# A change to a kernel

A Trainium2 kernel in Tile. Each change is traced through the code before it is run; then its result is given, and at the end why.

## The inputs

From the reference program:

~~~python
D_MODEL = 1024
BATCH = 1
SEQ = 256
DEPTH = 2
CTX_LEN = 256
GRID_W = 64
N_HEADS = 8
Q_LORA = 384
KV_LORA = 256
QK_NOPE = 64
QK_ROPE = 32
V_DIM = 64
QK_DIM = QK_NOPE + QK_ROPE
ROPE_BASE = 10000.0
Q_BLOCK = 128
F_GROUPS = 4
F_GROUP_W = 128
F_WIDTH = F_GROUPS * F_GROUP_W
RNN_WIDTH = 512
RNN_HEADS = 8
RNN_BLOCK = RNN_WIDTH // RNN_HEADS
RNN_CONV = 4
LRU_C = 8.0
D_FF = 2816
FFN_CONV = 3
N_BRANCH = 3
N_MOD = 6
EPS = 1e-6
IN_SIZES = (Q_LORA, KV_LORA, QK_ROPE, F_WIDTH, RNN_WIDTH, RNN_WIDTH, N_BRANCH * D_MODEL)
D_IN = Q_LORA + KV_LORA + QK_ROPE + F_WIDTH + 2 * RNN_WIDTH + N_BRANCH * D_MODEL
kernel_name = 'hybrid_mla_fnet_rglru_prefix_dit'
_drawn_inputs = setup_inputs
def setup_inputs(seed: int = 0) -> dict:
    key = jax.random.key(seed)
    ks = jax.random.split(key, 40)
    f32 = jnp.float32
    L, D = DEPTH, D_MODEL
    def nrm(k, shape, scale):
        return jax.random.normal(k, shape, f32) * scale
    def gain(k, shape):
        return 1.0 + 0.02 * jax.random.normal(k, shape, f32)
    u = jax.random.uniform(ks[20], (L, 2, RNN_WIDTH), f32, 0.9, 0.999)
    s = u ** (1.0 / LRU_C)
    rg_lambda = jnp.log(s) - jnp.log1p(-s)
    return {
        'x': nrm(ks[0], (BATCH, SEQ, D), 1.0),
        'c': nrm(ks[1], (BATCH, D), 1.0),
        'ctx': nrm(ks[2], (BATCH, CTX_LEN, D), 1.0),
        'c_ctx': nrm(ks[3], (D,), 1.0),
        'w_ada': nrm(ks[4], (L, D, N_MOD * D), 0.02),
        'b_ada': nrm(ks[5], (L, N_MOD * D), 0.02),
        'norm_mix': gain(ks[6], (L, D)),
        'norm_ffn': gain(ks[7], (L, D)),
        'w_in': nrm(ks[8], (L, D, D_IN), D ** -0.5),
        'q_norm': gain(ks[9], (L, Q_LORA)),
        'kv_norm': gain(ks[10], (L, KV_LORA)),
        'w_uq': nrm(ks[11], (L, Q_LORA, N_HEADS, QK_DIM), Q_LORA ** -0.5),
        'w_ukv': nrm(ks[12], (L, KV_LORA, N_HEADS, QK_NOPE + V_DIM), KV_LORA ** -0.5),
        'w_o_attn': nrm(ks[13], (L, N_HEADS * V_DIM, D), (N_HEADS * V_DIM) ** -0.5),
        'w_o_fourier': nrm(ks[14], (L, F_WIDTH, D), F_WIDTH ** -0.5),
        'rnn_conv_w': nrm(ks[15], (L, RNN_CONV, RNN_WIDTH), RNN_CONV ** -0.5),
        'rnn_conv_b': nrm(ks[16], (L, RNN_WIDTH), 0.02),
        'rg_w_a': nrm(ks[17], (L, 2, RNN_HEADS, RNN_BLOCK, RNN_BLOCK), RNN_BLOCK ** -0.5),
        'rg_b_a': nrm(ks[18], (L, 2, RNN_WIDTH), 0.02),
        'rg_w_x': nrm(ks[19], (L, 2, RNN_HEADS, RNN_BLOCK, RNN_BLOCK), RNN_BLOCK ** -0.5),
        'rg_b_x': nrm(ks[21], (L, 2, RNN_WIDTH), 0.02),
        'rg_lambda': rg_lambda,
        'w_o_rnn': nrm(ks[22], (L, RNN_WIDTH, D), RNN_WIDTH ** -0.5),
        'w_out': nrm(ks[23], (L, D, D), D ** -0.5),
        'w_up': nrm(ks[24], (L, D, 2 * D_FF), D ** -0.5),
        'ffn_conv_w': nrm(ks[25], (L, FFN_CONV, 2 * D_FF), FFN_CONV ** -0.5),
        'ffn_conv_b': nrm(ks[26], (L, 2 * D_FF), 0.02),
        'w_down': nrm(ks[27], (L, D_FF, D), D_FF ** -0.5),
        'final_norm': gain(ks[28], (D,)),
    }
def setup_inputs(seed=0):
    import zlib
    import numpy as np
    out = dict(_drawn_inputs(seed))
    spreads = {}
    factors = {'norm_mix': 3.616,
     'norm_ffn': 5.232,
     'q_norm': 8.0,
     'kv_norm': 8.0,
     'rg_b_a': 8.0,
     'rg_b_x': 8.0,
     'ffn_conv_b': 5.361,
     'final_norm': 2.696}
    for name, (base, spread) in spreads.items():
        noise = np.random.default_rng([zlib.crc32(name.encode()), seed]).standard_normal(out[name].shape)
        drawn = base * np.exp(spread * noise) if base else spread * noise
        out[name] = __import__('jax').numpy.asarray(drawn.astype(out[name].dtype))
    for name, factor in factors.items():
        out[name] = (out[name] * factor).astype(out[name].dtype)
    return out
~~~

## The kernel

This version passes the check below. Parts that the changes do not touch are left out, as marked.

~~~python
import math
from contextlib import ExitStack, contextmanager
import numpy as np
import concourse.bass as bass
import concourse.tile as tile
from concourse import mybir
from concourse.masks import make_identity
from concourse._compat import with_exitstack
F32 = mybir.dt.float32
F32R = mybir.dt.float32r
AF = mybir.ActivationFunctionType
ALU = mybir.AluOpType
AX = mybir.AxisListType
P = 128
RATE = 0.5
ATT = dict(sc=2, pt=1, mm=3, pv=1)
AHEAD = 1
D = 1024
SEQ = 256
CTX = 256
T = CTX + SEQ
DEPTH = 2
HEADS = 8
QL = 384
KVL = 256
NOPE = 64
ROPE = 32
VD = 64
GRID_W = 64
FG = 4
FW = 512
RNN = 512
DFF = 2816
NF = DFF // P
EPS = 1e-6
SCALE = (NOPE + ROPE) ** -0.5
C_CQ, C_CKV, C_KR, C_UF, C_UR, C_UG, C_GL = 0, 384, 640, 672, 1184, 1696, 2208
def constants():
    inv = (10000.0 ** (-np.arange(8, dtype=np.float32) / np.float32(8))).astype(np.float32)
    pos = np.arange(SEQ)
    row = (pos // GRID_W).astype(np.float32)
    col = (pos % GRID_W).astype(np.float32)
    ang = np.concatenate([row[:, None] * inv, col[:, None] * inv], axis=-1).astype(np.float32)
    c, s = np.cos(ang.astype(np.float64)).T, np.sin(ang.astype(np.float64)).T
    rot = np.zeros((64, T))
    rot[:32, :CTX] = 1.0
    rot[:32, CTX:] = np.concatenate([c, c])
    rot[32:, CTX:] = np.concatenate([-s, s])
    one = np.ones((64, T))
    rope = np.stack([np.concatenate([one, rot]), np.concatenate([rot, one])]).astype(np.float32)
    n = np.arange(SEQ)
    a = 2 * np.pi * ((n[:, None] * n[None, :]) % SEQ) / SEQ
    dft_l = np.concatenate([np.cos(a), np.sin(a)], axis=1) / math.sqrt(SEQ)
    n = np.arange(P)
    a = 2 * np.pi * ((n[:, None] * n[None, :]) % P) / P
    dft_c = np.concatenate([np.cos(a), -np.sin(a)], axis=1) / math.sqrt(P)
    sel = (np.arange(64)[:, None] % 32 == np.arange(P)[None, :] % 32).astype(np.float32)
    return {"rope": rope, "dft_l": dft_l.astype(np.float32), "dft_c": dft_c.astype(np.float32), "sel": sel}
@with_exitstack
def backbone(ctx: ExitStack, tc: tile.TileContext, a: dict, out: bass.AP):
    nc = tc.nc
    const = ctx.enter_context(tc.tile_pool(name="const", bufs=1))
    par = ctx.enter_context(tc.tile_pool(name="par", bufs=2))
    small = ctx.enter_context(tc.tile_pool(name="small", bufs=4))
    wp = ctx.enter_context(tc.tile_pool(name="wp", bufs=3))
    count = [0]
    def nm(s):
        count[0] += 1
        return f"{s}_{count[0]}"
    where = {}
    def slot(s, tag="n", dtype=F32R, w=512):
        pool, bufs = where[tag]
        return pool.tile([P, w], dtype, tag=tag, name=nm(s), bufs=bufs)
    def pair(s, tag, w=512):
        return slot(s + "h", tag, w=w), slot(s + "l", tag, w=w)
    @contextmanager
    def phase(name, **tags):
        with tc.tile_pool(name=nm(name), bufs=1, reuse_waits="tile") as pool:
            was = {t: where.get(t) for t in tags}
            where.update({t: (pool, n) for t, n in tags.items()})
            yield
            where.update(was)
    bank_of = {}
    @contextmanager
    def banks(alias={}, **tags):
        with tc.tile_pool(name=nm("banks"), bufs=1, space=bass.MemoryType.PSUM, reuse_waits="tile") as pool:
            was = dict(bank_of)
            bank_of.update({t: (pool, t, n) for t, n in tags.items()})
            bank_of.update({t: (pool, u, tags[u]) for t, u in alias.items()})
            yield
            bank_of.clear()
            bank_of.update(was)
    def bank(s, tag=None):
        pool, t, n = bank_of[tag or s]
        return pool.tile([P, 512], F32, tag=t, name=nm(s), bufs=n)
    def mm(o, lhsT, rhs, start, stop):
        nc.tensor.matmul(o, lhsT, rhs, start=start, stop=stop)
    def gemm(o, parts):
        n = len(parts)
        for i, (wh, wl, xh, xl) in enumerate(parts):
            mm(o, wh, xh, i == 0, False)
            mm(o, wh, xl, False, False)
            mm(o, wl, xh, False, i == n - 1)
    def copy(eng, out, in_):
        if eng is nc.scalar:
            nc.scalar.copy(out, in_)
        else:
            eng.tensor_copy(out, in_)
    def split(hi, lo, src, lo_eng=None, hi_eng=None):
        copy(hi_eng or nc.scalar, hi, src)
        (lo_eng or nc.vector).tensor_tensor(lo, src, hi, op=ALU.subtract)
    def chunk(src, kt, c, tag="raw"):
        t = slot("raw", tag, F32, 2048)
        v = t[:, : kt * c].rearrange("p (k c) -> p k c", c=c)
        tc.keep_in_program_order(nc.sync.dma_start(v, src))
        return v
    def chain(*gens):
        for g in gens:
            yield from g
    ticks = []
    def load(src, kt, c):
        if ticks:
            ticks[0]()
        return chunk(src.rearrange("(k p) c -> p k c", p=P), kt, c)
    wmode = {"hi": [nc.scalar], "lo": [nc.vector], "n": 0}
    def wunit(kt, c):
        return [
            wp.tile([P, 1024], F32R, tag=t, name=nm(t))[:, : kt * c].rearrange("p (k c) -> p k c", c=c) for t in ("wh", "wl")
        ]
    def wsplit(h, lo, v):
        n = wmode["n"]
        split(h, lo, v, wmode["lo"][n % len(wmode["lo"])], wmode["hi"][n % len(wmode["hi"])])
    def unit(v):
        h, lo = wunit(v.shape[1], v.shape[2])
        wsplit(h, lo, v)
        wmode["n"] += 1
        return h, lo
    def columns(w, c0, c1):
        kt = w.shape[0] // P
        for c in range(c0, c1, 256):
            n = min(256, c1 - c)
            v = load(w[:, c : c + n], kt, n)
            for j in range(0, n, P):
                yield unit(v[:, :, j : j + P])
    def run(main, side=None, every=1):
        while True:
            left = side is not None and next(side, True) is None
            for _ in range(every):
                if next(main, True) is not None and not left:
                    return
    def zip_steps(*gens):
        for g in gens:
            yield from g
    ctx.enter_context(phase("all", h=16, n=3, s=2, acc=1, raw=3))
    ctx.enter_context(banks(e=1))
    ident = const.tile([P, P], F32, tag="ident", name="ident")
    make_identity(nc, ident)
    ones = const.tile([P, P], F32, tag="ones", name="ones")
    nc.gpsimd.memset(ones, 1.0)
    eps = const.tile([P, 1], F32, tag="eps", name="eps")
# ... lines 161 to 166 left out
    cvec = const.tile([P, 8, 32], F32, tag="cvec", name="cvec")
    nc.gpsimd.memset(cvec, 0.0)
    nc.scalar.activation(cvec[:, :, 0:2], pc[:, 0:16].rearrange("p (s k) -> p k s", s=2), AF.Silu)
    xr = [const.tile([P, T], F32, tag=f"xr{j}", name=f"xr{j}") for j in range(8)]
    def load_tokens():
        toks = [chunk(a[n][0].rearrange("(k p) c -> p k c", p=P), 2, D, "first") for n in ("ctx", "x")]
        for j in range(8):
            pt = bank("pt", "lat")
            for tt in range(4):
                nc.tensor.transpose(pt[:, tt * P : (tt + 1) * P], toks[tt // 2][:, tt % 2, j * P : (j + 1) * P], ident)
            copy((nc.vector, nc.scalar)[j % 2], xr[j], pt)
    def load_tables():
        for e in range(2):
            nc.gpsimd.dma_start(rope[e], a["rope"][e])
        nc.gpsimd.dma_start(s32[0], a["sel"])
    rope = [const.tile([P, T], F32, tag=f"rope{e}", name=f"rope{e}") for e in range(2)]
    s32 = []
    sel = const.tile([64, P], F32R, tag="sel", name="sel")
    def params(l, eng, tag="raw", w=2048):
# ... lines 186 to 204 left out
        def fetch(i):
            r = 0
            for name, src, k in packs[i]:
                eng.dma_start(rows4[r : r + k, i, :], src)
                r += k
        def spread_out(i):
            n = sum(g[2] for g in packs[i])
            pp = bank("pp", "e")
            tc.keep_in_program_order(nc.tensor.transpose(pp[:, 0:n], rows4[0:n, i, :], ident[0:n, 0:n]))
            cols = par.tile([P, n], F32, tag=f"cols{i}", name=nm("cols"))
            nc.vector.tensor_copy(cols, pp[:, 0:n])
            r = 0
            for name, src, k in packs[i]:
                col[name] = cols[:, r : r + k]
                r += k
# ... lines 220 to 230 left out
        sm = lambda s: small.tile([P, 8], F32, tag="sp", name=nm(s), bufs=8)
# ... lines 232 to 253 left out
        cpos = par.tile([P, 8], F32, tag="cpos", name=nm("cpos"))
        nc.vector.tensor_scalar(cpos, sp, 8.0, None, op0=ALU.mult)
        cneg = par.tile([P, 8], F32, tag="cneg", name=nm("cneg"))
        nc.vector.tensor_scalar(cneg, sp, -8.0, None, op0=ALU.mult)
        col["cpos"], col["cneg"] = cpos, cneg
        yield
    def ada_steps(l, blk, col, res, tag="raw"):
        pa = bank("pa", "e")
        for k in range(8):
# ... lines 263 to 278 left out
        yield
    def ada_half(l, blk, hf, col, res, tag):
        pa = bank("pa", "lat")[:, 0:256]
        w = a["w_ada"][l][:, blk * 2048 : (blk + 1) * 2048].rearrange("(i q p) (c f) -> p i q c f", p=P, q=2, c=2)
# ... lines 283 to 301 left out
    def spread(steps, rate):
        n = [0.0]
        def tick():
            n[0] += rate
            while n[0] >= 1.0:
                n[0] -= 1.0
                next(steps, None)
        ticks[:] = [tick]
    def emit(steps, n=1 << 30):
        for _ in range(n):
            if next(steps, True):
                return
    def gains(scale, g, fs=(slice(0, 8),), t=None):
        if t is None:
            t = par.tile([P, 2, 8], F32, tag="gain", name=nm("gain"), bufs=2)
        for f in fs:
            gb = g[:, f].unsqueeze(1).to_broadcast([P, 2, f.stop - f.start])
            nc.vector.scalar_tensor_tensor(t[:, :, f], scale[:, :, f], 1.0, gb, op0=ALU.add, op1=ALU.mult)
        return t
    class SumSquares:
        def __init__(self, count, n, apart=1):
            self.summed, self.n, self.terms = count - apart, n, []
        def add(self, i, t, eng=nc.gpsimd, r=None):
            r = r or slice(0, self.n)
            apart = i - self.summed + 1
            if i == 0 or apart <= 0 or len(self.terms) == apart:
                sq = slot("sq", "s" if i else "acc", F32)
                if i == 0 or apart > 0:
                    self.terms.append(sq)
            else:
                sq = self.terms[apart]
            nc.scalar.activation(sq[:, r], t[:, r], AF.Square)
            if i > 0 and apart <= 0:
                eng.tensor_tensor(self.terms[0][:, r], self.terms[0][:, r], sq[:, r], op=ALU.add)
        def inv_rms(self, width, r=None):
# ... lines 337 to 343 left out
            r = small.tile([P, 4], F32, tag="r", name=nm("r"))[:, 0:ntt]
# ... lines 345 to 348 left out
        def inv_rms_rows(self, width, r=None):
            r = self.inv_rms(width, r)
            ntt = r.shape[1]
            rb = bank("rb")[:, 0 : ntt * P]
            for i in range(ntt):
                mm(rb[:, i * P : (i + 1) * P], r[:, i : i + 1].to_broadcast([P, P]), ident, True, True)
            return rb
    def modulate(j, h, r, rb, gain, shift):
        s, f = r.start // CTX, slot("hf", "n", F32)
        g, b = gain[:, s, j : j + 1], shift[:, s, j : j + 1]
        nc.vector.scalar_tensor_tensor(f[:, r], xr[j][:, r], g, rb, op0=ALU.mult, op1=ALU.mult)
        nc.scalar.activation(h[0][:, r], f[:, r], AF.Identity, bias=b)
        nc.vector.scalar_tensor_tensor(h[1][:, r], f[:, r], b, h[0][:, r], op0=ALU.add, op1=ALU.subtract)
    def streams(t0):
        return [slice(s * CTX, (s + 1) * CTX) for s in range(t0 // CTX, 2)]
    def modulated(hs, squares, t0, scale, col, shift, norm="norm_ffn"):
        rbs = []
        def emit_stream(r):
            rbs.append((r, squares.inv_rms_rows(D, slice(r.start - t0, r.stop - t0))))
            if r.stop == T:
                gain = gains(scale, col[norm])
                hs.extend(pair("h", "h") for _ in range(8))
                for r, rb in rbs:
                    for j, h in enumerate(hs):
                        modulate(j, h, r, rb, gain, shift)
        return emit_stream
    def normed(tiles, g, width, n, tag):
        sq = SumSquares(len(tiles), n)
        for i, t in enumerate(tiles):
            sq.add(i, t[:, 0:n], nc.vector)
        rb = sq.inv_rms_rows(width)
        res = []
        for i, t in enumerate(tiles):
            f = slot("nf", "n", F32)
            nc.vector.scalar_tensor_tensor(f[:, 0:n], t[:, 0:n], g[:, i : i + 1], rb, op0=ALU.mult, op1=ALU.mult)
            hi, lo = pair("n", tag, n)
            split(hi, lo, f[:, 0:n])
            res.append((hi, lo))
        return res
    def project(u, xs, r, parts=None, tag="mm"):
        hv, lv = u
        o = bank("proj", tag)[:, 0 : r.stop - r.start]
        for q in parts or [r]:
            oq = o[:, q.start - r.start : q.stop - r.start]
            gemm(oq, [(hv[:, k, :], lv[:, k, :], xs[k][0][:, q], xs[k][1][:, q]) for k in range(len(xs))])
        return o
    ALL = slice(0, T)
    def mixer(l, col, ada_cols, last, h, tiles_of, steps, squares, first, then, open_banks):
        t0 = CTX if last else 0
        W = T - t0
        NS = W // CTX
        X, Y = slice(t0, T), slice(0, W)
        w_in = a["w_in"][l]
        def latents():
            v2 = slot("raw", "raw", F32, 2048)[:, 0:1280].rearrange("p (k c) -> p k c", c=160)
            vs = []
            for half in range(2):
                r = slice(half * 512, (half + 1) * 512)
                vs.append(load(w_in[r, 0:512], 4, 512))
                nc.sync.dma_start(
                    v2[:, 4 * half : 4 * half + 4, :], w_in[r, 512:672].rearrange("(k p) c -> p k c", p=P)
                )
                yield
            parts = ((0, 0, P, ALL), (1, P, P, ALL), (0, P, 64, ALL), (2, 0, P, X), (2, P, P, X), (1, 0, P, X))
            os, us = [], []
            def units(half):
                uh, ul = wunit(4, 192)
                v = v2[:, 4 * half : 4 * half + 4, :]
                for d0, c0, w in ((0, 0, 160), (160, 144, 16), (176, 128, 16)):
                    wsplit(uh[:, :, d0 : d0 + w], ul[:, :, d0 : d0 + w], v[:, :, c0 : c0 + w])
                us[:] = [(uh, ul), unit(vs[half][:, :, 256:512]), unit(vs[half][:, :, 0:256])]
            def partial(half, i):
                ui, c0, m, r = parts[i]
                c = slice(c0, c0 + m)
                qs = streams(0) if l > 0 and half == 0 and r.start == 0 else [r]
                for q in qs:
                    o = os[i][:, q.start - r.start : q.stop - r.start]
                    for k in range(4):
                        (hh, hl), first, end = h[4 * half + k], half == 0 and k == 0 and q is qs[0], half == 1 and k == 3
                        mm(o, us[ui][0][:, k, c], hh[:, q], first, False)
                        mm(o, us[ui][0][:, k, c], hl[:, q], False, False)
                        mm(o, us[ui][1][:, k, c], hh[:, q], False, end)
            def evacuated(i, tag):
                t = slot("lr", tag, F32, parts[i][3].stop - parts[i][3].start)
                copy(nc.scalar, t, os[i])
                return t
            units(0)
            yield
            os[:] = [bank("lat")[0 : p[2], 0 : p[3].stop - p[3].start] for p in parts]
            tiles_of(0)
            yield
            tiles_of(1)
            for i in range(6):
                partial(0, i)
            yield
            units(1)
            for i in range(3):
                partial(1, i)
            ckv = [evacuated(1, "pt"), evacuated(0, "pt")]
            ckvn = normed(ckv, col["kv_norm"], KVL, T, "ckvn")
            for i in range(3, 6):
                partial(1, i)
            kf = slot("kf", "n", F32)
            nc.vector.tensor_tensor(kf[0:64, :], os[2], rope[1][0:64, :], op=ALU.mult)
            krh, krl = pair("kr", "pr")
            split(krh[0:64, :], krl[0:64, :], kf[0:64, :])
            o = bank("krot", "rb")
            mm(o, sel, krh[0:64, :], True, False)
            mm(o, sel, krl[0:64, :], False, True)
            keys = []
            for i in range(nkeys):
                two = []
                for e in range(2):
                    hi, lo = pair("k", "key")
                    r = slice(64, 128) if e == 0 else slice(0, 64)
                    split(hi[r, :], lo[r, :], o[r, :])
                    two.append((hi, lo))
                keys.append(two)
            cq = [evacuated(i, "att") for i in (3, 4, 5)]
            lats.extend((cq, ckvn, keys))
            yield
        def fourier():
            U = []
            for half in range(2):
                v = load(w_in[:, C_UF + half * 256 : C_UF + (half + 1) * 256], 8, 256)
                us = [unit(v[:, 0:4, :]), unit(v[:, 4:8, :])]
                f = slice(half * 256, (half + 1) * 256)
                for i in range(W // P):
                    r = slice(t0 + i * P, t0 + (i + 1) * P)
                    o = bank("uf", "mg")[:, 0:256]
                    gemm(
                        o,
                        [
                            (h[k][0][:, r], h[k][1][:, r], us[k // 4][0][:, k % 4, :], us[k // 4][1][:, k % 4, :])
                            for k in range(8)
                        ],
                    )
                    if half == 0:
                        U.append(pair("U", "U" if last else "M"))
                    split(U[i][0][:, f], U[i][1][:, f], o)
            v = load(a["dft_l"], 2, 512)
            dl = []
            for k in range(2):
                dl.append(pair("dl", "ri"))
                split(*dl[k], v[:, k, :])
            v = load(a["dft_c"], 1, 256)
            dch, dcl = pair("dc", "av")
            split(dch[:, 0:256], dcl[:, 0:256], v[:, 0, :])
            res = []
            for g in range(FG):
                r = slice(g * P, (g + 1) * P)
                hi, lo = pair("f", "br", W)
                for s in range(NS):
                    o = bank("fa", "mg")
                    gemm(o, [(U[2 * s + k][0][:, r], U[2 * s + k][1][:, r], *dl[k]) for k in range(2)])
                    ah, al = slot("ah", "hd"), slot("al", "gw")
                    split(ah, al, o)
                    o = bank("ff", "mg")[:, 0:256]
                    gemm(
                        o,
                        [
                            (dch[:, c], dcl[:, c], ah[:, 2 * c.start : 2 * c.stop], al[:, 2 * c.start : 2 * c.stop])
                            for c in (slice(0, P), slice(P, 2 * P))
                        ],
                    )
                    c = slice(s * CTX, (s + 1) * CTX)
                    split(hi[:, c], lo[:, c], o)
                res.append((hi, lo))
            return res
        def attention(att, cq, ckvn, keys):
            vals, heads, cqn = {}, {}, []
            def values(hf):
                v = load(a["w_ukv"][l].rearrange("d h e -> d (h e)")[:, hf * 512 : (hf + 1) * 512], 2, 512)
                kvh, kvl = wunit(2, 512)
                v4, h4, l4 = [w.rearrange("p k (h e) -> p k h e", e=VD) for w in (v, kvh, kvl)]
                for z in range(2):
                    wsplit(h4[:, :, 4 * z : 4 * z + 4, :], l4[:, :, 4 * z : 4 * z + 4, :], v4[:, :, z::2, :])
                vals[hf] = []
                for tt in range(4):
                    r = slice(tt * P, (tt + 1) * P)
                    o = bank("v", "mm")[:, 0:256]
                    gemm(o, [(ckvn[k][0][:, r], ckvn[k][1][:, r], kvh[:, k, 256:], kvl[:, k, 256:]) for k in range(2)])
                    if tt % 2 == 0:
                        hi, lo = pair("v", "val")
                    c = slice((tt % 2) * 256, (tt % 2 + 1) * 256)
                    split(hi[:, c], lo[:, c], o)
                    vals[hf].append((hi[:, c], lo[:, c]))
                return kvh, kvl
            def nopes(p, kvh, kvl):
                o = bank("kn", "mm")
                c = slice((p % 2) * P, (p % 2 + 1) * P)
                gemm(o, [(kvh[:, k, c], kvl[:, k, c], *ckvn[k]) for k in range(2)])
                kp = keys[p % nkeys]
                split(kp[0][0][0:64, :], kp[0][1][0:64, :], o[0:64, :])
                split(kp[1][0][64:128, :], kp[1][1][64:128, :], o[64:128, :])
            def queries(p):
                v = load(a["w_uq"][l].rearrange("d h e -> d (h e)")[:, p * 192 : (p + 1) * 192], 3, 192)
                qh, ql = wunit(3, 256)
                for d0, c0, w in (
                    (0, 0, 96), (96, 80, 16), (112, 64, 16),
                    (128, 160, 32), (160, 176, 16), (176, 160, 16), (192, 96, 64),
                ):
                    wsplit(qh[:, :, d0 : d0 + w], ql[:, :, d0 : d0 + w], v[:, :, c0 : c0 + w])
                for e in range(2):
                    c = slice(e * P, (e + 1) * P)
                    o = project((qh[:, :, c], ql[:, :, c]), cqn, Y)
                    f = slot("qf", "n", F32)
                    nc.vector.tensor_tensor(f[:, Y], o, rope[e][:, X], op=ALU.mult)
                    hi, lo = pair("q", "q", W)
                    split(hi, lo, f[:, Y], nc.gpsimd)
                    heads[p, e] = (hi, lo)
            def scores(p, e, s):
                nk = T if s == NS - 1 else CTX
                qh, ql = heads[p, e]
                kh, kl = keys[p % nkeys][e]
                probs = []
                for i in range(2):
                    o = bank("sc")[:, 0:nk]
                    r = slice(s * CTX + i * P, s * CTX + (i + 1) * P)
                    gemm(o, [(qh[:, r], ql[:, r], kh[:, 0:nk], kl[:, 0:nk])])
                    mx = small.tile([P, 1], F32, tag="mx", name=nm("mx"))
                    nc.vector.reduce_max(mx, o, axis=AX.X)
                    nmx = small.tile([P, 1], F32, tag="nmx", name=nm("nmx"))
                    nc.vector.tensor_scalar(nmx, mx, -SCALE, None, op0=ALU.mult)
                    pr = slot("pr", "pr", F32)
                    sm = small.tile([P, 1], F32, tag="sm", name=nm("sm"))
                    nc.scalar.activation(pr[:, 0:nk], o, AF.Exp, bias=nmx, scale=SCALE, accum_out=sm)
                    rs = small.tile([P, 1], F32, tag="rs", name=nm("rs"))
                    nc.vector.reciprocal(rs, sm)
                    nc.vector.tensor_scalar(pr[:, 0:nk], pr[:, 0:nk], rs, None, op0=ALU.mult)
                    probs.append(pr)
                return probs, nk // P
            def transposed(probs, nkt):
                pts = []
                for k2 in range(nkt // 2):
                    o = bank("pt")
                    for z in range(2):
                        for i in range(2):
                            kt = 2 * k2 + z
                            c = slice(z * 256 + i * P, z * 256 + (i + 1) * P)
                            nc.tensor.transpose(o[:, c], probs[i][:, kt * P : (kt + 1) * P], ident)
                    hi, lo = pair("pt", "pt")
                    split(hi, lo, o)
                    pts.append((hi, lo))
                return pts, nkt
            pvs = {}
            def weighted(pts, nkt, p, e, s):
                if s == 0:
                    pvs[e] = bank("pv")
                    if e == 0:
                        att.append(pair("at", "att", W))
                dst = pvs[e][0:VD, s * CTX : (s + 1) * CTX]
                cv = slice(((p % 2) * 2 + e) * VD, ((p % 2) * 2 + e + 1) * VD)
                for kt in range(nkt):
                    hi, lo = pts[kt // 2]
                    z = slice((kt % 2) * 256, (kt % 2 + 1) * 256)
                    vh, vl = vals[p // 2][kt]
                    mm(dst, vh[:, cv], hi[:, z], kt == 0, False)
                    mm(dst, vh[:, cv], lo[:, z], False, False)
                    mm(dst, vl[:, cv], hi[:, z], False, kt == nkt - 1)
                if s == NS - 1:
                    r = slice(e * VD, (e + 1) * VD)
                    split(att[p][0][r, :], att[p][1][r, :], pvs[e][0:VD, Y])
                    emit(steps, 1 if last else 2)
            kv = values(0)
            nopes(0, *kv)
            cqn.extend(normed(cq, col["q_norm"], QL, W, "cqn"))
            queries(0)
            items = [(p, e, s) for p in range(4) for e in range(2) for s in range(NS)]
            per = 2 * NS
            sc, tr = {}, {}
            for k in range(len(items) + 2):
                if k < len(items):
                    sc[k] = scores(*items[k])
                if 0 <= k - 1 < len(items):
                    tr[k - 1] = transposed(*sc.pop(k - 1))
                p = k // per + 1
                if k % per == AHEAD and p < 4:
                    if p % 2 == 0:
                        kv = values(p // 2)
                    nopes(p, *kv)
                    queries(p)
                if k >= 2:
                    weighted(*tr.pop(k - 2), *items[k - 2])
                yield
        def recurrent(res):
            cw, cb = col["conv_w"], col["conv_b"]
            def gate_weights(j):
                wh, wl = pair("gw", "gw")
                v = par.tile([P, 4, 64], F32, tag="rg", name=nm("rg"), bufs=1)
                for g, name in enumerate(("rg_w_a", "rg_w_x")):
                    for d in range(2):
                        nc.sync.dma_start(
                            v[:, 2 * g + d, :], a[name][l][d, 2 * j : 2 * j + 2].rearrange("h i o -> (h i) o")
                        )
                nc.gpsimd.memset(wh.bitcast(F32), 0.0)
                nc.gpsimd.memset(wl.bitcast(F32), 0.0)
                h3, l3 = [x.rearrange("p (g o) -> p g o", g=4) for x in (wh, wl)]
                for r in (slice(0, 64), slice(64, 128)):
                    split(h3[r, :, r], l3[r, :, r], v[r], nc.vector, nc.vector)
                return wh, wl
            gw = gate_weights(0)
            for j in range(4):
                wh, wl = gw
                v = slot("raw", "raw", F32, 2048).rearrange("p (z k c) -> p z k c", z=2, c=P)
                for z, c in enumerate((C_UR, C_UG)):
                    c += j * P
                    nc.sync.dma_start(v[:, z], w_in[:, c : c + P].rearrange("(k p) c -> p k c", p=P))
# ... lines 657 to 661 left out
                for k, w in ((1, cw[:, 4 + j : 5 + j]), (0, cw[:, j : j + 1])):
                    d = 2 - k
                    nc.vector.scalar_tensor_tensor(
                        u3[:, :, d:], o3[:, :, : 256 - d], w, u3[:, :, d:], op0=ALU.mult, op1=ALU.add
                    )
                nc.vector.scalar_tensor_tensor(
                    u3[:, :, :255], o3[:, :, 1:], cw[:, 12 + j : 13 + j], u3[:, :, :255], op0=ALU.mult, op1=ALU.add
                )
                ug = slot("gug", "ug", F32, W)
                nc.scalar.activation(ug[:, Y], og, AF.Gelu_apprx_tanh)
                uh, ul = pair("uu", "u")
                split(uh, ul, u)
                rs, gs, av = {}, {}, {}
                for d in range(2):
                    for g, bias, dst in ((0, col["rg_b_a"], rs), (1, col["rg_b_x"], gs)):
                        o = bank("gt", "rc")
                        c = slice((2 * g + d) * P, (2 * g + d + 1) * P)
                        gemm(o, [(wh[:, c], wl[:, c], uh, ul)])
                        dst[d] = slot("ri", "ri", F32)
                        nc.scalar.activation(dst[d], o, AF.Sigmoid, bias=bias[:, 4 * d + j : 4 * d + j + 1])
                if j < 3:
                    gw = gate_weights(j + 1)
                for d in range(2):
                    dj, r, gi = 4 * d + j, rs[d], gs[d]
                    av[d] = slot("av", "av", F32)
                    nc.scalar.activation(av[d], r, AF.Exp, scale=col["cneg"][:, dj : dj + 1])
                    nc.scalar.activation(r, r, AF.Tanh, scale=col["cpos"][:, dj : dj + 1])
                    a2 = slot("a2", "hd", F32)
                    nc.gpsimd.tensor_tensor(a2, av[d], av[d], op=ALU.mult)
                    nc.vector.scalar_tensor_tensor(r, a2, 1.0, r, op0=ALU.add, op1=ALU.mult)
                    nc.gpsimd.tensor_tensor(gi, gi, u, op=ALU.mult)
                for d in range(2):
                    r, gi, ad = rs[d], gs[d], av[d]
                    nc.scalar.activation(r, r, AF.Sqrt)
                    nc.vector.tensor_tensor(gi, gi, r, op=ALU.mult)
                    if d == 0:
                        nc.vector.tensor_tensor_scan(r, ad, gi, 0.0, op0=ALU.mult, op1=ALU.add)
                    else:
                        for q, init in ((slice(0, CTX), 0.0), (slice(CTX, T), r[:, 0:1])):
                            nc.vector.tensor_tensor_scan(
                                r[:, q][:, ::-1], ad[:, q][:, ::-1], gi[:, q][:, ::-1], init, op0=ALU.mult, op1=ALU.add
                            )
                y = slot("y", "hd", F32)
                nc.gpsimd.tensor_tensor(y[:, Y], rs[0][:, X], rs[1][:, X], op=ALU.add)
                nc.vector.tensor_tensor(y[:, Y], y[:, Y], ug[:, Y], op=ALU.mult)
                hi, lo = pair("y", "br", W)
                split(hi, lo, y[:, Y], nc.gpsimd)
                res.append((hi, lo))
                yield
        M, merged = [None] * 8, []
        def merge(b, br, wo, gofs):
            for mp in range(4):
                gu = columns(w_in, gofs + mp * 256, gofs + (mp + 1) * 256)
                sg = []
                for _ in range(2):
                    o = project(next(gu), h, X, None, "mg")
                    g = slot("sg", "M" if b == 0 else "sg", F32, W)
                    nc.scalar.activation(g, o, AF.Sigmoid)
                    sg.append(g)
                wu = unit(load(a[wo][l][:, mp * 256 : (mp + 1) * 256], 4, 256))
                for z in range(2):
                    m = 2 * mp + z
                    c = slice(z * P, (z + 1) * P)
                    o = project((wu[0][:, :, c], wu[1][:, :, c]), br, Y, None, "mg")
                    g = sg[z]
                    nc.vector.tensor_tensor(g, o, g, op=ALU.mult)
                    if b == 0:
                        M[m] = g
                    elif b == 1:
                        nc.gpsimd.tensor_tensor(M[m], M[m], g, op=ALU.add)
                    else:
                        nc.vector.tensor_tensor(M[m], M[m], g, op=ALU.add)
                        hi, lo = slot("mh", "br", w=W), slot("ml", "att", w=W)
                        split(hi, lo, M[m])
                        merged.append((hi, lo))
                yield
        nkeys = 2
        def project_out():
            held = []
            for m, u in enumerate(columns(a["w_out"][l], 0, D)):
                held.append((m, u))
                if m < 6:
                    finish(held, merged, [Y], ada_cols[1][:, :, 0:8], t0, squares)
                elif m == 7:
                    first()
                    finish(held, merged, ranges(t0), ada_cols[1][:, :, 0:8], t0, squares, None, then)
        att, rnn, lats = [], [], []
        lat = latents()
        for _ in range(3):
            next(lat)
            yield
        lat_banks = open_banks()
        for _ in range(2):
            next(lat)
            yield
        with phase("mix", att=8):
            if last:
                tags = dict(key=8, val=4, cqn=6, ckvn=4, q=6, pr=4, pt=8)
            else:
                tags = dict(key=8, val=4, cqn=6, ckvn=4, q=4, pr=4, pt=6)
            with phase("mla", **tags):
                next(lat)
                lat_banks.close()
                with banks(dict(rb="mm"), **ATT):
                    run(attention(att, *lats))
            tags = dict(M=8, br=12, sg=2, gw=2, u=3, ri=4, av=2, hd=2, ug=1)
            if last:
                tags.update(U=4, br=16, gw=4, u=4, ri=7, av=3, hd=4)
            with phase("branch", **tags), banks(dict(rb="rc", out="mg"), mg=3, rc=4):
                four = fourier()
                wmode["hi"] = [nc.vector]
                if last:
                    spread(steps, RATE)
                run(zip_steps(merge(0, four, "w_o_fourier", C_GL + D), merge(1, att, "w_o_attn", C_GL)), recurrent(rnn), 2)
                wmode["hi"] = [nc.scalar]
                run(merge(2, rnn, "w_o_rnn", C_GL + 2 * D))
                emit(steps)
                ticks.clear()
                project_out()
    def residual(m, o, gate, t0, q):
        for r in streams(t0):
            s, y = r.start // CTX, slice(r.start - t0, r.stop - t0)
            if q.start <= y.start < q.stop:
                nc.vector.scalar_tensor_tensor(
                    xr[m][:, r], o[:, y], gate[:, s, m : m + 1], xr[m][:, r], op0=ALU.mult, op1=ALU.add
                )
    def ranges(t0):
        return [slice(r.start - t0, r.stop - t0) for r in streams(t0)]
    def finish(held, xs, qs, gate, t0, squares, also=None, then=None):
        os = [bank("out")[:, 0 : T - t0] for _ in held]
        for q in qs:
            for (m, (uh, ul)), o in zip(held, os):
                gemm(o[:, q], [(uh[:, k, :], ul[:, k, :], xs[k][0][:, q], xs[k][1][:, q]) for k in range(len(xs))])
                residual(m, o, gate, t0, q)
                squares.add(m, xr[m][:, t0:], r=q)
                if also:
                    also(m)
            if then:
                then(slice(q.start + t0, q.stop + t0))
        held.clear()
    def ahead(units, n=1):
        return chain([next(units) for _ in range(n)], units)
    def ffn(l, col, ada_cols, last, h, ups, steps, squares, first, then):
        t0 = CTX if last else 0
        W = T - t0
        X, Y = slice(t0, T), slice(0, W)
# ... lines 808 to 813 left out
        def conv(o, f, name):
            c = slot(name, "c", F32, W)
            nc.scalar.activation(c, o, AF.Identity, scale=fw[1][:, f : f + 1], bias=fb[:, f : f + 1])
            c3, o3 = [x.rearrange("p (s t) -> p s t", t=CTX) for x in (c, o)]
            nc.vector.scalar_tensor_tensor(
                c3[:, :, 1:], o3[:, :, :255], fw[0][:, f : f + 1], c3[:, :, 1:], op0=ALU.mult, op1=ALU.add
            )
            nc.vector.scalar_tensor_tensor(
                c3[:, :, :255], o3[:, :, 1:], fw[2][:, f : f + 1], c3[:, :, :255], op0=ALU.mult, op1=ALU.add
            )
            return c
        def down(k0, k1):
            held, gate = [], ada_cols[2][:, :, 8:16]
            for m in range(8):
                v = load(a["w_down"][l][k0 * P : k1 * P, m * P : (m + 1) * P], k1 - k0, P)
                if k1 == NF:
                    held.append((m, unit(v)))
                    if m < 6:
                        finish(held, gT[k0:k1], [Y], gate, t0, squares, to_tokens if last else None)
                    elif m == 7:
                        if steps:
                            emit(steps)
                            first()
                        finish(held, gT[k0:k1], ranges(t0), gate, t0, squares, to_tokens if last else None, then)
                else:
                    units = []
                    for x in range(0, k1 - k0, 7):
                        y = min(x + 7, k1 - k0)
                        uh, ul = unit(v[:, x:y, :])
                        units += [(uh[:, i, :], ul[:, i, :]) for i in range(y - x)]
                    o = bank("down", "mm")[:, Y]
                    gemm(o, [(*units[k - k0], *gT[k]) for k in range(k0, k1)])
                    residual(m, o, gate, t0, Y)
        with phase("ffn", gT=32, c=8), banks(dict(out="mm"), mm=5, rb=2):
            for i in range(0, NF, 2):
                rs = streams(t0) if i == 0 else None
                us = [conv(project(next(ups), h, X, rs), i + z, "up") for z in range(2)]
                for z in range(2):
                    g = conv(project(next(gts), h, X, rs), NF + i + z, "gate")
                    nc.scalar.activation(g, g, AF.Gelu_apprx_tanh)
                    nc.gpsimd.tensor_tensor(g, g, us[z], op=ALU.mult)
                    hi, lo = pair("gT", "gT", W)
                    split(hi, lo, g)
                    gT.append((hi, lo))
                if i == 12:
# ... lines 859 to 861 left out
    fn = const.tile([P, 8], F32, tag="fn", name="fn")
    ys = []
    def to_tokens(j):
        if not ys:
            ys.extend([slot("y", "h", F32) for _ in range(2)] for _ in range(2))
        f = slot("yf", "n", F32)
        nc.vector.tensor_scalar(f[:, 0:SEQ], xr[j][:, CTX:], fn[:, j : j + 1], None, op0=ALU.mult)
        pt = bank("yt", "rb")
        for i in range(2):
            nc.tensor.transpose(pt[:, i * P : (i + 1) * P], f[:, i * P : (i + 1) * P], ident)
        for i in range(2):
            c = slice((j % 4) * P, (j % 4 + 1) * P)
            copy((nc.vector, nc.scalar)[i], ys[i][j // 4][:, c], pt[:, i * P : (i + 1) * P])
    columns_of = [{} for _ in range(DEPTH)]
    adas = [[par.tile([P, 2, 16], F32, tag=f"ada{b}", name=nm("ada")) for b in range(3)] for _ in range(DEPTH)]
    ada = lambda l, b: ada_steps(l, b, columns_of[l], adas[l][b])
    def latent_banks():
        stack = ExitStack()
        stack.enter_context(banks(lat=6, rb=1))
        return stack
# ... lines 882 to 885 left out
    gain = par.tile([P, 2, 8], F32, tag="gain", name=nm("gain"), bufs=2)
    def first_tiles(half):
        gains(adas[0][0][:, :, 8:16], columns_of[0]["norm_mix"], (slice(4 * half, 4 * half + 4),), gain)
        shift = adas[0][0][:, :, 0:8]
        for j in range(4 * half, 4 * half + 4):
            (hi, lo), n0, hf = h[j], first_n[j], slot("hf", "n", F32)
            for s in range(2):
                q = slice(s * CTX, (s + 1) * CTX)
                g, b = gain[:, s, j : j + 1], shift[:, s, j : j + 1]
                nc.vector.tensor_scalar(hf[:, q], n0[:, q], g, b, op0=ALU.mult, op1=ALU.add)
                nc.scalar.activation(hi[:, q], n0[:, q], AF.Identity, scale=g, bias=b)
            nc.vector.tensor_tensor(lo, hf, hi, op=ALU.subtract)
    def first_up(l):
        ups.append(ahead(columns(a["w_up"][l], 0, DFF)))
    h_ffn, sq_ffn, ups, then = [], SumSquares(8, T, 2), [], []
    mix = mixer(0, columns_of[0], adas[0], False, h, first_tiles, chain(ada(0, 1), ada(0, 2)), sq_ffn, lambda: first_up(0), lambda r: then[0](r), lambda: lat_banks)
# ... lines 902 to 931 left out
    def final_gains():
        rows = slot("fr", "s", F32)[0:8, 0:P]
        nc.gpsimd.dma_start(rows, a["final_norm"].rearrange("(r p) -> r p", p=P))
        yield
        pf = bank("pf", "e")
        tc.keep_in_program_order(nc.tensor.transpose(pf[:, 0:8], rows, ident[0:8, 0:8]))
        nc.vector.tensor_copy(fn, pf[:, 0:8])
        yield
# ... lines 940 to 945 left out
    mix = mixer(
        1, columns_of[1], adas[1], True, h_mix, lambda half: None, steps_mix, sq_ffn,
        lambda: ups1.append(ahead(columns(a["w_up"][1], 0, DFF))), to_ffn, latent_banks,
    )
# ... lines 950 to 961 left out
_INS = [
# ... lines 963 to 966 left out
def kernel(**inputs):
# ... lines 968 to 973 left out
    for n, v in data.items():
        arrays[f"in_{n}_dram"] = v
        aps[n] = nc.dram_tensor(f"in_{n}_dram", v.shape, mybir.dt.from_np(v.dtype), kind="ExternalInput").ap()
    out = nc.dram_tensor("out_0_dram", (1, SEQ, D), F32, kind="ExternalOutput").ap()
# ... lines 978 to 982 left out
~~~

## The check

Each version is built for the chip and then run in the instruction-level simulator with its race detector on. The run must end, and the outputs must be finite and agree with the reference within bounds. A version can fail by a data race, a semaphore race, a deadlock, NaN or inf, wrong values, a read of memory that it has not written, or a refusal by the build. The simulator fills memory that was never written with NaN and refuses most reads of bytes that still belong to an earlier tile. Tile gives a tile its slot at its first write; tiles of one tag take their slots in the order in which the code first writes them, while other ready work may be reordered; a deadlock over slots is found when the kernel is built. The race detector takes semaphore waits and drains, with what follows from them, as order. Queue order serves between TensorE's matmuls and transposes, except in the row-tile case below; on another engine it does not order a compute instruction's write after an earlier compute instruction's read, whatever the distance. It also counts as data races, when nothing orders them, two engines on one PSUM bank and 32-partition quadrant, reads included; two matmuls from different row tiles of one tiling mode into one bank and quadrant; and two Pool instructions in which different Q7 cores both read or both write the same 16 partitions, the cores being counted from each operand's start partition. A wait on an engine's compute instruction covers its earlier compute instructions. Most reads of SBUF or PSUM bytes last written under another tensor's name are refused, padding included.

## Change 1, to the kernel above

~~~diff
--- before.py
+++ after.py
@@ -15,6 +15,8 @@
 RATE = 0.5
 ATT = dict(sc=2, pt=1, mm=3, pv=1)
 AHEAD = 1
+FILL0 = 1
+FILLS = (2, 4, 6)
 D = 1024
 SEQ = 256
 CTX = 256
@@ -26,6 +28,7 @@
 NOPE = 64
 ROPE = 32
 VD = 64
+HALF = SEQ // 2
 GRID_W = 64
 FG = 4
 FW = 512
@@ -50,7 +53,7 @@
     rope = np.stack([np.concatenate([one, rot]), np.concatenate([rot, one])]).astype(np.float32)
     n = np.arange(SEQ)
     a = 2 * np.pi * ((n[:, None] * n[None, :]) % SEQ) / SEQ
-    dft_l = np.concatenate([np.cos(a), np.sin(a)], axis=1) / math.sqrt(SEQ)
+    dft_l = np.concatenate([np.cos(a)[:, : HALF + 1], np.sin(a)[:, 1:HALF]], axis=1) / math.sqrt(SEQ)
     n = np.arange(P)
     a = 2 * np.pi * ((n[:, None] * n[None, :]) % P) / P
     dft_c = np.concatenate([np.cos(a), -np.sin(a)], axis=1) / math.sqrt(P)
@@ -467,15 +470,14 @@
             cq = [evacuated(i, "att") for i in (3, 4, 5)]
             lats.extend((cq, ckvn, keys))
             yield
-        def fourier():
-            U = []
+        def features(U, tag, where):
             for half in range(2):
                 v = load(w_in[:, C_UF + half * 256 : C_UF + (half + 1) * 256], 8, 256)
                 us = [unit(v[:, 0:4, :]), unit(v[:, 4:8, :])]
                 f = slice(half * 256, (half + 1) * 256)
                 for i in range(W // P):
                     r = slice(t0 + i * P, t0 + (i + 1) * P)
-                    o = bank("uf", "mg")[:, 0:256]
+                    o = bank("uf", where)[:, 0:256]
                     gemm(
                         o,
                         [
@@ -484,38 +486,60 @@
                         ],
                     )
                     if half == 0:
-                        U.append(pair("U", "U" if last else "M"))
+                        U.append(pair("U", tag))
                     split(U[i][0][:, f], U[i][1][:, f], o)
-            v = load(a["dft_l"], 2, 512)
+                    yield
+        def fourier(U):
+            v = load(a["dft_l"], 2, SEQ)
             dl = []
             for k in range(2):
-                dl.append(pair("dl", "ri"))
-                split(*dl[k], v[:, k, :])
+                hi, lo = pair("dl", "ri")
+                split(hi[:, 0:SEQ], lo[:, 0:SEQ], v[:, k, :])
+                dl.append((hi[:, 0:SEQ], lo[:, 0:SEQ]))
             v = load(a["dft_c"], 1, 256)
             dch, dcl = pair("dc", "av")
             split(dch[:, 0:256], dcl[:, 0:256], v[:, 0, :])
-            res = []
-            for g in range(FG):
-                r = slice(g * P, (g + 1) * P)
-                hi, lo = pair("f", "br", W)
-                for s in range(NS):
-                    o = bank("fa", "mg")
-                    gemm(o, [(U[2 * s + k][0][:, r], U[2 * s + k][1][:, r], *dl[k]) for k in range(2)])
-                    ah, al = slot("ah", "hd"), slot("al", "gw")
-                    split(ah, al, o)
-                    o = bank("ff", "mg")[:, 0:256]
+            def positions(two):
+                o = bank("fa", "mg")
+                for z, (g, s) in enumerate(two):
+                    r = slice(g * P, (g + 1) * P)
                     gemm(
-                        o,
-                        [
-                            (dch[:, c], dcl[:, c], ah[:, 2 * c.start : 2 * c.stop], al[:, 2 * c.start : 2 * c.stop])
-                            for c in (slice(0, P), slice(P, 2 * P))
-                        ],
+                        o[:, z * SEQ : (z + 1) * SEQ],
+                        [(U[2 * s + k][0][:, r], U[2 * s + k][1][:, r], *dl[k]) for k in range(2)],
                     )
-                    c = slice(s * CTX, (s + 1) * CTX)
-                    split(hi[:, c], lo[:, c], o)
-                res.append((hi, lo))
+                ah, al = slot("ah", "hd"), slot("al", "gw")
+                split(ah, al, o)
+                return ah, al
+            def channels(two, ah, al):
+                o = bank("ff", "mg").rearrange("p (z n) -> p z n", z=2)
+                ah, al = [x.rearrange("p (z n) -> p z n", z=2) for x in (ah, al)]
+                cos, sin = slice(0, P), slice(P, 2 * P)
+                for c, n, t in (
+                    (cos, slice(0, HALF), F32R), (sin, slice(HALF, SEQ), F32R), (cos, slice(HALF, HALF + 1), F32)
+                ):
+                    w, x = [y[:, c].bitcast(t) for y in (dch, dcl)], [y[:, :, n].bitcast(t) for y in (ah, al)]
+                    gemm(o[:, :, n], [(*w, *x)])
+                f2 = slot("ff", "n", F32)
+                f = f2.rearrange("p (z n) -> p z n", z=2)
+                nc.scalar.copy(f[:, :, 0 : HALF + 1], o[:, :, 0 : HALF + 1])
+                nc.vector.tensor_tensor(
+                    f[:, :, SEQ - 1 : HALF : -1], f[:, :, 1:HALF], o[:, :, HALF + 1 :], op=ALU.subtract
+                )
+                nc.vector.tensor_tensor(f[:, :, 1:HALF], f[:, :, 1:HALF], o[:, :, HALF + 1 :], op=ALU.add)
+                for z in range(0, 2, NS):
+                    hi, lo = pair("f", "br", W)
+                    split(hi, lo, f2[:, z * CTX : z * CTX + W], nc.gpsimd)
+                    res.append((hi, lo))
+            res, was = [], None
+            work = [(g, s) for g in range(FG) for s in range(NS)]
+            for i in range(0, len(work), 2):
+                now = (work[i : i + 2], *positions(work[i : i + 2]))
+                if was:
+                    channels(*was)
+                was = now
+            channels(*was)
             return res
-        def attention(att, cq, ckvn, keys):
+        def attention(att, cq, ckvn, keys, fill):
             vals, heads, cqn = {}, {}, []
             def values(hf):
                 v = load(a["w_ukv"][l].rearrange("d h e -> d (h e)")[:, hf * 512 : (hf + 1) * 512], 2, 512)
@@ -610,6 +634,7 @@
                     r = slice(e * VD, (e + 1) * VD)
                     split(att[p][0][r, :], att[p][1][r, :], pvs[e][0:VD, Y])
                     emit(steps, 1 if last else 2)
+            emit(fill, FILL0)
             kv = values(0)
             nopes(0, *kv)
             cqn.extend(normed(cq, col["q_norm"], QL, W, "cqn"))
@@ -628,6 +653,8 @@
                         kv = values(p // 2)
                     nopes(p, *kv)
                     queries(p)
+                if k in FILLS:
+                    next(fill, None)
                 if k >= 2:
                     weighted(*tr.pop(k - 2), *items[k - 2])
                 yield
@@ -754,7 +781,8 @@
         for _ in range(2):
             next(lat)
             yield
-        with phase("mix", att=8):
+        U = []
+        with phase("mix", att=8, **(dict(U=4) if last else {})):
             if last:
                 tags = dict(key=8, val=4, cqn=6, ckvn=4, q=6, pr=4, pt=8)
             else:
@@ -763,12 +791,16 @@
                 next(lat)
                 lat_banks.close()
                 with banks(dict(rb="mm"), **ATT):
-                    run(attention(att, *lats))
+                    fill = features(U, "U", "mm") if last else iter(())
+                    run(attention(att, *lats, fill))
+                    emit(fill)
             tags = dict(M=8, br=12, sg=2, gw=2, u=3, ri=4, av=2, hd=2, ug=1)
             if last:
-                tags.update(U=4, br=16, gw=4, u=4, ri=7, av=3, hd=4)
+                tags.update(br=16, gw=4, u=4, ri=7, av=3, hd=4)
             with phase("branch", **tags), banks(dict(rb="rc", out="mg"), mg=3, rc=4):
-                four = fourier()
+                if not last:
+                    emit(features(U, "M", "mg"))
+                four = fourier(U)
                 wmode["hi"] = [nc.vector]
                 if last:
                     spread(steps, RATE)
~~~

### Trace

1. Hunks, in diff order.
- Constants `FILL0 = 1`, `FILLS = (2, 4, 6)`, `HALF = 128` are new.
- `dft_l` shrinks from [256, 512] to cosine columns 0..128 plus sine columns 1..127, so [256, 256].
- `features(U, tag, where)` is split out of `fourier` and becomes a generator that yields after each `i`. It touches `raw`, `wh`/`wl`, the U tag and a PSUM tag.
- `fourier(U)` is rewritten with `positions` and `channels`, on tags `raw`, `ri`, `av`, `hd`, `gw`, `n`, `br`, `mg`.
- `attention` gains `fill`: `emit(fill, FILL0)` before `values(0)`, and `next(fill, None)` at k in `FILLS`.
- The `mix` phase gets U=4 in the last layer, and `branch` loses it.
- The fill is built on `"mm"` for the last layer and is empty otherwise. The first layer emits `features(U, "M", "mg")` in `branch`.

2. `dft_l`: 129 + 127 = 256 columns. `load(a["dft_l"], 2, SEQ)` gives [128, 2, 256], which matches. `dl` writes and reads only `hi[:, 0:SEQ]`, so no unwritten bytes are read.

3. `positions`: two groups of 256 columns fill one `fa` bank. The second group's start clears the bank's bits only after the first group has issued its last matmul. The Trainium skill says on its PSUM page that a clear removes bits and not data, so the first sum stands. `split(ah, al, o)` reads 512 written columns.

4. `channels`: is column 128 of `o` wrong? `(sin, slice(HALF, SEQ))` first writes sine times the Nyquist cosine there. The third entry, `(cos, slice(HALF, HALF + 1))`, starts a new group and overwrites that column. TensorE writes land in issue order by the same PSUM page. It closes. Its F32 views are of both operands, so the dtypes match.

5. Arithmetic: `f[0..128]` takes the cosine part. `f[:, :, SEQ - 1 : HALF : -1]` covers 255..129, which is 127 elements, against `f[1..127]` and `o[129..255]`. For k = 1, f[255] = E[1] − S[1]; then f[1] = E[1] + S[1]. The minus sign is already in `dft_c`. The subtraction is emitted before the in-place add. Each VectorE instruction has one PSUM input, and the Pool `split` reads and writes SBUF only. Values agree.

6. Pairing: with NS = 2, items (0,0),(0,1) give one pair of W = 512. With NS = 1, items (0,0),(1,0) give two pairs of W = 256. `res` has 4 pairs either way. The order is positions 0, positions 1, channels 0, positions 2; at most two `ah` and two `al` are live, which `hd=2` and `gw=2` hold.

7. Space: the last layer's `mla` phase now coexists with U, 4 × 2 KiB. Listed tags there: att 8, key 16, val 8, cqn 6, ckvn 8, q 6, pr 8, pt 16, U 8 = 84 KiB. The first layer needs att 16, key 16, val 8, cqn 12, ckvn 8, q 8, pr 8, pt 12 = 88 KiB on the same outer pools. The peak does not rise.

8. PSUM: `uf` uses tag `mm` of 3 banks; 2 + 1 + 3 + 1 + the outer `e` = 8. U's four slots suit W // P = 2 pairs. `emit(fill)` after attention drains the generator's end. For the first layer `iter(())` returns at once.

9. Weight slots in the last layer. `wp` has `bufs=3` for `wh` and for `wl`. Can the fill hold slots across its yield while attention asks for more? By hand, with NS = 1, W // P = 2, `per` = 2:
- `emit(fill, 1)`: `us = [unit(v[:, 0:4, :]), unit(v[:, 4:8, :])]` takes two `wh` slots, A and B. Row block i = 0 is multiplied, then the yield.
- `values(0)`: `wunit(2, 512)` takes the third slot, C, returned as `kv`.
- `nopes(0, *kv)` reads C.
- `queries(0)`: `qh, ql = wunit(3, 256)` needs a fourth slot, first written by its `wsplit`.

10. Which of A, B, C can be freed before that write? A and B are read again by row block i = 1, because its `gemm` uses `us[k // 4]` for k in 0..7. That block is emitted by `if k in FILLS: next(fill, None)` first at k = 2. C is read again by `nopes(p, *kv)` at k = 1 (1 % 2 == AHEAD, p = 1, and `p % 2 == 0` is false, so `kv` is not renewed). All three have readers after `queries(0)` in the code.

11. Could the scheduler run one of those later readers early and so free a slot? Block i = 1 needs U slots, `us` and `h`, all available, but its output is `bank("uf", "mm")`. The `mm` tiles are first written in code order: uf(0), four `v`, `kn`, the `rb` alias, `proj` e = 0, `proj` e = 1, `kn` of p = 1, the two `proj` of `queries(1)`, then uf(1). So uf(1) follows `proj` of `queries(0)`. That `proj` reads `qh`, which waits for a slot. `nopes(1)` writes `bank("kn", "mm")`, also after `proj` of `queries(0)`, so C is blocked the same way.

12. The cycle is closed: `qh` waits for A, B or C; A and B wait for uf(1), C waits for the second `kn`; both wait for `proj` of `queries(0)`; that waits for `qh`. More `mm` banks would not change the order, and `wl` has the same three slots. It does not depend on timing. In the earlier code attention held only `kv` and the current query unit, two of three.

13. Other places, briefly: with half 1 begun at k = 4 and ended at k = 6, the `queries(3)` at k = 5 meets the same count: two feature units, `kv` and the query unit. The first layer has no fill, so its attention is unaffected, and its `features` runs without interleaving. The `raw` slots of `features` are freed by the splits and are not held over its yield.

14. Weighing: the Fourier algebra, bank starts, unwritten bytes and space close. The slot cycle in layer 1 at `queries(0)` is certain on every schedule that keeps the first-write order within a tag, and it is found when the kernel is built. The forecast is a deadlock. `attention` is partly left out, but the lines that decide are printed.

Verdict before the run: it deadlocks (chance of passing: 5 in 100).

### Result

The version deadlocked.

~~~text
DeadlockException: Deadlock detected!
Tile rg_1754_9007 (needed by I-9008, InstDMACopy from kernel.py::668) is waiting for a slot of tag 'rg' of pool 'par' (bufs=1); all of that tag's slots are held by rg_1732_8898.
Tile wh_1464_7868 (needed by I-7870, InstTensorCopy from kernel.py::109) is waiting for a slot of tag 'wh' of pool 'wp' (bufs=3); all of that tag's slots are held by wh_1429_7734, wh_1431_7738, wh_1437_7773.
Tile raw_1572_8255 (needed by I-8256, InstDMACopy from kernel.py::118) is waiting for a slot of tag 'raw' of pool 'all_1' (bufs=3); all of that tag's slots are held by raw_1463_7866, raw_1505_8001, raw_1560_8196.
If the tiles on a line above must be live at the same time, raise bufs= for their tag or give some of them another tag.
  line 1010, in kernel: with tile.TileContext(nc) as tc:
~~~

## Trying a fix

Steps 9 to 12 found this: `wh_1464_7868` is `qh` of `queries(0)`; `wh_1429_7734` and `wh_1431_7738` are A and B, `wh_1437_7773` is C. The `raw` and `rg` lines follow. Yielding once per half ends each feature pair before attention resumes, covering step 13's `queries(3)` too.

~~~diff
--- before.py
+++ after.py
@@ -489,5 +489,5 @@
                         U.append(pair("U", tag))
                     split(U[i][0][:, f], U[i][1][:, f], o)
-                    yield
+                yield
         def fourier(U):
             v = load(a["dft_l"], 2, SEQ)
~~~

Half 0 now finishes before `values(0)`, so `kv` and `qh` find slots. Half 1 runs at k = 2, after `nopes(1)` and `queries(1)`, the last readers of the first `kv` and that query unit; its two units are done before `values(1)` at k = 3. Slot totals and banks stay. The call at k = 4 only ends the generator. The remaining risk is in `channels`, which the deadlock hid: its one-column F32 group and reversed slice. Chance of passing: 85 in 100.

The patched version passed the check.

The pass bears out the slot cycle and shows that the one-column group and the reversed slice hold here; no hunk ran alone, and the patched version was not run on a chip. The patch cures the fault. It gives up interleaving between the two row blocks of a half. In `FILLS = (2, 4, 6)` the 4 only ends the generator and the 6 does nothing. "covering step 13's `queries(3)` too" rests on a false count.

## Why change 1 failed

What decides the case is Tile's rule that tiles of one tag are first written in code order: other ready work may be reordered, but a tile's first write does not move ahead of that of an earlier waiting tile of its tag. Before the change, `fourier` multiplied each half's row blocks without a yield and in the later `branch` phase, so no feature unit stayed live across a request from attention.

On a chip. The build stops while the instructions are being ordered, so no program exists and nothing reaches a chip.

The trace in hindsight. The cause reached is the real one, and steps 9 to 12 decided it. Step 12's remark on more `mm` banks was not run.

Step 13 is false about `queries(3)` at k = 5. Its count is one too high: `nopes(p, *kv)` with p = 3 is the last reader of that `kv` and comes before `queries(3)` in the code and in `mm` order, so the query unit can take the slot of `kv` and no second cycle closes there. The patched version has no such span, since half 1 is done at k = 2. The original span from k = 4 to k = 6 was not run without the cycle at `queries(0)`.

Step 14 says that `attention` is partly left out, but it is printed in full. What is left out lies in code that it calls, such as `inv_rms`.

The patched version, with the same Fourier lines, settles the doubts in steps 2 to 8 for this check only.

To carry over. When a generator that holds pool slots is interleaved with code drawing on the same tag, add the slots live at every yield to those that the other code needs live before the generator resumes, and compare the sum with `bufs`. Where it is larger, check whether every reader that could free a slot stands behind the waiting code, through data, a slot or a tag's first-write order.
